# A change to a kernel

A Trainium2 kernel in Tile for eight cores. Each change is traced through the code before it is run; then its result is given, and at the end why.

## The inputs

From the reference program:

~~~python
D_MODEL = 1024
BATCH = 1
SEQ = 256
DEPTH = 2
CHUNK = 64
N_MIXERS = 2
N_HEADS_A = 16
HEAD_DIM_A = D_MODEL // N_HEADS_A
LEFT_CHUNKS = 8
BAND = (LEFT_CHUNKS + 1) * CHUNK
REL_CLIP = 128
N_HEADS_B = 16
HEAD_DIM_B = D_MODEL // N_HEADS_B
SB_BLOCK = 128
D_FF = 2816
ALPHA = (2.0 * DEPTH) ** 0.25
BETA = (8.0 * DEPTH) ** -0.25
LN_EPS = 1e-5
N_A_LAYERS = (DEPTH + N_MIXERS - 1) // N_MIXERS
N_B_LAYERS = DEPTH // N_MIXERS
kernel_name = "hybrid_chunked_relbias_stickbreaking_macaron_deepnorm"
_drawn_inputs = setup_float32
def setup_float32(seed: int = 0) -> dict:
    key = jax.random.key(0)
    ks = jax.random.split(key, 16)
    d_sc = D_MODEL ** -0.5
    f_sc = D_FF ** -0.5
    x = jax.random.normal(ks[0], (BATCH, SEQ, D_MODEL), jnp.float32)
    def qkv_weights(k, n):
        kq, kk, kv = jax.random.split(k, 3)
        wq = jax.random.normal(kq, (n, D_MODEL, D_MODEL), jnp.float32) * d_sc
        wk = jax.random.normal(kk, (n, D_MODEL, D_MODEL), jnp.float32) * d_sc
        wv = jax.random.normal(kv, (n, D_MODEL, D_MODEL), jnp.float32) * (d_sc * BETA)
        return jnp.concatenate([wq, wk, wv], axis=-1)
    w_qkv_a = qkv_weights(ks[1], N_A_LAYERS)
    w_o_a = jax.random.normal(ks[2], (N_A_LAYERS, D_MODEL, D_MODEL), jnp.float32) * (d_sc * BETA)
    rel_bias = jax.random.normal(ks[3], (2 * REL_CLIP + 1, N_HEADS_A), jnp.float32) * 0.5
    w_qkv_b = qkv_weights(ks[4], N_B_LAYERS)
    w_o_b = jax.random.normal(ks[5], (N_B_LAYERS, D_MODEL, D_MODEL), jnp.float32) * (d_sc * BETA)
    ffn_w_gate = jax.random.normal(ks[6], (DEPTH, 2, D_MODEL, D_FF), jnp.float32) * d_sc
    ffn_w_up = jax.random.normal(ks[7], (DEPTH, 2, D_MODEL, D_FF), jnp.float32) * d_sc
    ffn_w_down = jax.random.normal(ks[8], (DEPTH, 2, D_FF, D_MODEL), jnp.float32) * (f_sc * BETA)
    ln_g = 1.0 + 0.02 * jax.random.normal(ks[9], (DEPTH, 3, D_MODEL), jnp.float32)
    ln_b = 0.02 * jax.random.normal(ks[10], (DEPTH, 3, D_MODEL), jnp.float32)
    return {"x": x, "w_qkv_a": w_qkv_a, "w_o_a": w_o_a, "rel_bias": rel_bias,
            "w_qkv_b": w_qkv_b, "w_o_b": w_o_b, "ffn_w_gate": ffn_w_gate,
            "ffn_w_up": ffn_w_up, "ffn_w_down": ffn_w_down, "ln_g": ln_g, "ln_b": ln_b}
def setup_float32(seed=0):
    import zlib
    import numpy as np
    out = dict(_drawn_inputs(seed))
    spreads = {}
    factors = {'rel_bias': 4.443}
    for name, (base, spread) in spreads.items():
        noise = np.random.default_rng([zlib.crc32(name.encode()), seed]).standard_normal(out[name].shape)
        drawn = base * np.exp(spread * noise) if base else spread * noise
        out[name] = __import__('jax').numpy.asarray(drawn.astype(out[name].dtype))
    for name, factor in factors.items():
        out[name] = (out[name] * factor).astype(out[name].dtype)
    return out
def setup_inputs():
    return {k: jnp.asarray(v).astype(jnp.bfloat16) for k, v in setup_float32(0).items()}
~~~

## The kernel

This version passes the check below.

~~~python
import concourse.bass as bass
from concourse import mybir
BF = mybir.dt.bfloat16
F32 = mybir.dt.float32
F32R = mybir.dt.float32r
AF = mybir.ActivationFunctionType
ALU = mybir.AluOpType
AX = mybir.AxisListType
R8 = ("core_a", "core_b", "hbm")
D, S, DFF = 1024, 256, 2816
DT = D // 128
HALF = 128
NS = {"f": [(0, 0, 512, 512), (1, 0, 256, 512), (1, 256, 256, 513)],
      "a": [(0, 0, 256, 512), (0, 256, 256, 513), (1, 0, 256, 512), (1, 256, 256, 513)],
      "last": [(q, 0, 256, 256) for q in range(4)]}
PW = {"f": 512, "a": 512, "last": 256}
OUTS = ((0, 512), (512, 512))
OWN = 16
FC = DFF // 8
FT = [0, 128, FC - 128]
ALPHA = 4.0 ** 0.25
EPS = 1e-5
NEG = -1.0e30
RANGE = 2.0 ** 64
CAP = 44.4
def input_shard_spec():
    return {
        "w_o_a": (None, R8, None),
        "w_o_b": (None, R8, None),
        "rel_bias": (None, R8),
        "ffn_w_gate": (None, None, None, R8),
        "ffn_w_up": (None, None, None, R8),
        "ffn_w_down": (None, None, R8, None),
    }
def kernel(tc, ins, outs):
    nc = tc.nc
    x, out = ins["x"], outs[0]
    from contextlib import ExitStack
    with ExitStack() as ctx:
        const = ctx.enter_context(tc.sbuf_pool(name="const", bufs=1))
        wpool = ctx.enter_context(tc.sbuf_pool(name="weights", bufs=1))
        xch = ctx.enter_context(tc.sbuf_pool(name="xch", bufs=1))
        sb = ctx.enter_context(tc.sbuf_pool(name="sb", bufs=2))
        pmm = ctx.enter_context(tc.psum_pool(name="pmm", bufs=4))
        pdn = ctx.enter_context(tc.psum_pool(name="pdn", bufs=2))
        pln = ctx.enter_context(tc.psum_pool(name="pln", bufs=2))
        pid = nc.sync.partition_id()
        xt = const.tile([128, 2, D], BF, name="xt")
        xo = const.tile([2 * OWN, D], BF, name="xo")
        gbt = const.tile([96, 128], BF, name="gbt")
        tb = const.tile([128, 2, 2], BF, name="tb")
        tb2 = const.tile([1, 2], BF, name="tb2")
        wg, wu, wd = {}, {}, {}
        for i in range(2):
            for j in range(2):
                wg[i, j] = wpool.tile([128, DT, FC], BF, name=f"wg{i}{j}")
                wu[i, j] = wpool.tile([128, DT, FC], BF, name=f"wu{i}{j}")
                wd[i, j] = wpool.tile([128, 3, D], BF, name=f"wd{i}{j}")
        wqkv = [wpool.tile([128, DT, 3, 128], BF, name=f"wqkv{i}") for i in range(2)]
        wo = [wpool.tile([128, 1, D], BF, name=f"wo{i}") for i in range(2)]
        def ld_gate(i, j, k0, k1):
            return nc.sync.dma_start(out=wg[i, j][:, k0:k1, :], in_=ins["ffn_w_gate"][i, j].rearrange("(k p) f -> p k f", p=128)[:, k0:k1, :])
        def ld_up(i, j, k0, k1):
            return nc.sync.dma_start(out=wu[i, j][:, k0:k1, :], in_=ins["ffn_w_up"][i, j].rearrange("(k p) f -> p k f", p=128)[:, k0:k1, :])
        def ld_down(i, j, part=None):
            src = ins["ffn_w_down"][i, j]
            r = []
            if part != 1:
                for k in range(2):
                    r.append(nc.sync.dma_start(out=wd[i, j][:, k, :], in_=src[k * 128:(k + 1) * 128, :]))
            if part != 0:
                r.append(nc.sync.dma_start(out=wd[i, j][32:128, 2, :], in_=src[256:352, :]))
            return tuple(r)
        def ld_qkv(i, c, k0=0, k1=DT):
            w = ins["w_qkv_a" if i == 0 else "w_qkv_b"][0]
            return nc.sync.dma_start(
                out=wqkv[i][:, k0:k1, c, :],
                in_=w.rearrange("(k p) f -> p k f", p=128)[:, k0:k1, bass.ds(pid * 128 + c * D, 128)])
        def ld_row(dst, name):
            base = ins[name][1, 2, :]
            src = bass.AP(tensor=base.tensor, offset=base.offset, ap=[[128, DT], [0, OWN], [1, 128]])
            return nc.sync.dma_start(out=dst[:], in_=src)
        def ld_wo(i):
            return nc.sync.dma_start(out=wo[i][:, 0, :], in_=ins["w_o_a" if i == 0 else "w_o_b"][0])
        nc.sync.dma_start(out=xt[:, 0, :], in_=x[0, 0:128, :])
        ld_gate(0, 0, 0, 4)
        ld_gate(0, 0, 4, 8)
        nc.sync.dma_start(out=xt[:, 1, :], in_=x[0, 128:256, :])
        for h in range(2):
            nc.sync.dma_start(out=xo[h * OWN:(h + 1) * OWN, :], in_=x[0, bass.ds(pid * OWN + h * HALF, OWN), :])
        ld_up(0, 0, 0, 4)
        ld_up(0, 0, 4, 8)
        nc.scalar.dma_start(out=tb[:], in_=ins["rel_bias"][0:256, :].rearrange("(c p) h -> p c h", p=128))
        nc.scalar.dma_start(out=tb2[:], in_=ins["rel_bias"][256:257, :])
        ld_down(0, 0)
        nc.sync.dma_start(out=gbt[0:48, :], in_=ins["ln_g"].rearrange("i j (k p) -> (i j k) p", p=128))
        nc.sync.dma_start(out=gbt[48:96, :], in_=ins["ln_b"].rearrange("i j (k p) -> (i j k) p", p=128))
        ident = const.tile([128, 128], BF, name="ident")
        nc.gpsimd.memset(ident[:], 0.0)
        nc.gpsimd.affine_select(out=ident[:], in_=ident[:], compare_op=ALU.not_equal, fill=1.0, base=0,
                                pattern=[[-1, 128]], channel_multiplier=1)
        antij = const.tile([128, 128], BF, name="antij")
        nc.gpsimd.memset(antij[:], 0.0)
        nc.gpsimd.affine_select(out=antij[:], in_=antij[:], compare_op=ALU.not_equal, fill=1.0, base=-127,
                                pattern=[[1, 128]], channel_multiplier=1)
        nc.scalar.preload_act_table_set("natural_log_exp_and_others")
        irange = const.tile([128, 1], F32, name="irange")
        identr = const.tile([128, 128], F32R, name="identr")
        oner = const.tile([128, 128], F32R, name="oner")
        unit = const.tile([128, 1], F32, name="unit")
        negm = const.tile([128, 128], BF, name="negm")
        ones = const.tile([128, 128], BF, name="ones")
        one1 = const.tile([1, 128], BF, name="one1")
        identf = const.tile([32, 32], F32, name="identf")
        self_ = const.tile([128, OWN], F32, name="self")
        sel = const.tile([128, OWN], BF, name="sel")
        nsel8 = const.tile([128, DT, OWN], BF, name="nsel8")
        warm = const.tile([128, 512], BF, name="warm")
        selw = const.tile([128, 240], BF, name="selw")
        same = const.tile([128, 128], F32R, name="same")
        grow = const.tile([128, 128], BF, name="grow")
        brow = const.tile([128, 128], BF, name="brow")
        ntrif = const.tile([128, 2, 128], F32, name="ntrif")
        ntri = const.tile([128, 2, 128], F32R, name="ntri")
        nc.gpsimd.memset(ntrif[:], -1.0)
        nc.gpsimd.affine_select(out=ntrif[:, 0, :], in_=ntrif[:, 0, :], compare_op=ALU.is_ge, fill=0.0, base=0,
                                pattern=[[-1, 128]], channel_multiplier=1)
        def constants():
            nc.vector.memset(warm[:], 0.0)
            nc.vector.memset(irange[:], 1.0 / RANGE)
            nc.scalar.activation(unit[:], irange[:], AF.Ln)
            nc.scalar.activation(unit[:], unit[:], AF.Exp, scale=-1.0)
            nc.gpsimd.memset(wd[0, 0][0:32, 2, :], 0.0)
            nc.gpsimd.memset(negm[:], 0.0)
            nc.gpsimd.affine_select(out=negm[:], in_=negm[:], compare_op=ALU.is_gt, fill=NEG, base=0,
                                    pattern=[[-1, 128]], channel_multiplier=1)
            nc.gpsimd.tensor_copy(identr[:], ident[:])
            nc.gpsimd.tensor_scalar_mul(oner[:], ntrif[:, 1, :], -1.0)
            nc.gpsimd.tensor_copy(ntri[:], ntrif[:])
            for ij in ((0, 1), (1, 0), (1, 1)):
                nc.gpsimd.memset(wd[ij][0:32, 2, :], 0.0)
            nc.vector.memset(ones[:], 1.0 / D)
            nc.vector.memset(one1[:], 1.0)
            nc.vector.tensor_copy(identf[:], ident[0:32, 0:32])
            nc.vector.tensor_reduce(out=self_[:], in_=ident[:].rearrange("p (r t) -> p t r", r=8), axis=AX.X, op=ALU.add)
            nc.vector.tensor_copy(sel[:], self_[:])
            nc.vector.tensor_scalar_mul(nsel8[:], self_[:].unsqueeze(1).to_broadcast([128, DT, OWN]), -1.0 / D)
            nc.gpsimd.memset(selw[:], 0.0)
            nc.gpsimd.tensor_copy(selw[:, 112:128], self_[:])
            nc.gpsimd.tensor_scalar_mul(same[:], nsel8[:].rearrange("p k t -> p (k t)"), -1.0)
        xT0 = [const.tile([128, DT, HALF], BF, name=f"xT0{h}") for h in range(2)]
        def load_xT(h):
            for n in range(2):
                tp = pdn.tile([128, 4, HALF], BF, name="tp", tag="dn")
                for k in range(4):
                    nc.tensor.transpose(tp[:, k, :], xt[:, h, (n * 4 + k) * 128:(n * 4 + k + 1) * 128], ident[:])
                (nc.scalar.copy if n else nc.vector.tensor_copy)(xT0[h][:, n * 4:(n + 1) * 4, :], tp[:])
        def warm_up(n):
            wp = pdn.tile([128, 512], F32, name="wp", tag="dn")
            for _ in range(n):
                nc.tensor.matmul(wp[:], warm[:, 0:128], warm[:], start=True, stop=True)
        gb = const.tile([128, 96], F32, name="gb")
        mbs = const.tile([128, 6], F32, name="mbs")
        bc = const.tile([128, 48], F32, name="bc")
        bbf = const.tile([128, 48], BF, name="bbf")
        def load_ln_consts():
            gp = pln.tile([128, 96], BF, name="gp", tag="ln")
            nc.tensor.transpose(gp[:], gbt[:], ident[0:96, 0:96])
            nc.vector.tensor_copy(gb[:], gp[:])
            nc.vector.tensor_copy(bbf[:], gb[:, 48:96])
        def setup_ln_consts():
            bp = pln.tile([128, 48], F32, name="bp", tag="ln")
            nc.tensor.matmul(bp[:], ones[:], bbf[:], start=True, stop=True)
            nc.vector.tensor_reduce(out=mbs[:], in_=bp[:].rearrange("p (l k) -> p l k", l=6), axis=AX.X, op=ALU.add)
            nc.vector.tensor_tensor(out=bc[:].rearrange("p (l k) -> p l k", l=6), in0=gb[:, 48:96].rearrange("p (l k) -> p l k", l=6),
                                    in1=mbs[:].unsqueeze(2).to_broadcast([128, 6, DT]), op=ALU.subtract)
        ax = {}
        def setup_residual():
            xm = const.tile([2 * OWN, 1], F32, name="xm")
            xj = const.tile([2 * OWN, D], BF, name="xj")
            with nc.allow_low_precision(reason="only the sum is used, and it is float32"):
                nc.vector.tensor_scalar(xj[:], xo[:], -1.0 / D, None, op0=ALU.mult, op1=ALU.add, accum_out=xm[:])
            xd = const.tile([2 * OWN, 2 * OWN], F32R, name="xd")
            nc.vector.tensor_scalar_mul(xd[:], identf[:], xm[:])
            yield
            xp = pln.tile([128, DT, 2 * OWN], F32, name="xp", tag="ln")
            nc.tensor.matmul(xp[:], oner[0:2 * OWN, :], xd[:].unsqueeze(1).to_broadcast([2 * OWN, DT, 2 * OWN]), start=True, stop=False, skip_group_check=True)
            for k in range(DT):
                nc.tensor.matmul(xp[:, k, :], xo[:, k * 128:(k + 1) * 128], ident[0:2 * OWN, 0:2 * OWN], start=False, stop=True, skip_group_check=True)
            yield
            for h in range(2):
                ax[h] = sb.tile([128, DT, OWN], F32R, name=f"ax{h}")
                nc.vector.tensor_scalar_mul(ax[h][:], xp[:, :, h * OWN:(h + 1) * OWN], ALPHA)
        scr = nc.dram_tensor("relscr", [2, 384], BF)
        biasF = const.tile([128, 2, 256], BF, name="biasF")
        def setup_unit():
            nc.vector.reciprocal(unit[:], unit[:])
        def setup_bias():
            rp = pln.tile([2, 384], F32, name="rp", tag="ln")
            nc.tensor.matmul(rp[:, 256:384], tb[:, 0, :], antij[:], start=True, stop=True)
            nc.tensor.matmul(rp[:, 128:256], tb[:, 1, :], antij[:], start=True, stop=True)
            nc.tensor.matmul(rp[:, 0:128], tb2[:], one1[:], start=True, stop=True)
            rb = const.tile([2, 384], BF, name="rb")
            nc.vector.tensor_copy(rb[:], rp[:])
            nc.sync.dma_start(out=scr[:, :], in_=rb[:])
            ld_qkv(0, 0)
            ld_qkv(0, 1, 0, 4)
        def ld_bias():
            base = scr[0, :]
            src = bass.AP(tensor=base.tensor, offset=base.offset, ap=[[1, 128], [384, 2], [1, 256]])
            return nc.sync.dma_start(out=biasF[:], in_=src)
        NL = 6
        plan = [("f", 0, 0), ("a", 0), ("f", 0, 1), ("f", 1, 0), ("a", 1), ("f", 1, 1)]
        def way(l, h):
            return "last" if (l, h) == (NL - 1, 1) else plan[l][0]
        recv = {(l, h): [xch.tile([128, PW[way(l, h)] + 2], BF, name=f"recv{l}{h}{n}") for n in range(D // PW[way(l, h)])]
                for l in range(NL) for h in range(2)}
        full = {(l, h): [xch.tile([128, 8, DT // 2, OWN], BF, name=f"full{l}{h}{n}") for n in range(2)] for l in range(NL - 1) for h in range(2)}
        outf = {h: [xch.tile([128, cw // 128, 128], BF, name=f"outf{h}{n}") for n, (_, cw) in enumerate(OUTS)] for h in range(2)}
        shared = [t[:] for p in list(recv.values()) + list(full.values()) + list(outf.values()) for t in p]
        cc = ctx.enter_context(tc.collective(replica_groups=[list(range(8))], shared_outs=shared, sems=8 * NL + 2))
        sems = iter(cc.sems)
        pending = []
        def load_behind(ins):
            if ins is not None and pending:
                for f in pending.pop(0):
                    r = f()
                    for d in (r if isinstance(r, tuple) else (r,)):
                        tc.add_manual_dep(d.ins, ins.ins.name,
                                          mybir.DependencyInfo(mybir.DependencyClass.Sync, mybir.DependencyReason.DATA),
                                          reason="load behind exchange")
        def exchange(dst, src, behind, **kw):
            s = next(sems)
            inc = cc.remote_dma_broadcast_einops(dst, src, remote_sem=s, **kw)
            cc.wait_inc(s, inc, acquire=[dst], expected_ns=1600)
            load_behind(behind)
        def xk(l, h, k):
            if l == 0:
                return xT0[h][:, k, :].rearrange("p (r t) -> p r t", r=8)
            return full[l - 1, h][k // 4][:, :, k % 4, :]
        parts = {(n, h): [const.tile([128, 514], BF, name=f"part{n}{h}{q}") for q in range(2)] for n in range(2) for h in range(2)}
        for p in parts.values():
            nc.gpsimd.memset(p[0][:, 513:514], 0.0)
        lastp = [const.tile([128, 258], BF, name=f"lastp{q}") for q in range(4)]
        for p in lastp:
            nc.gpsimd.memset(p[:, 257:258], 0.0)
        def scatter(l, h, lhs_list, w, scale):
            nk = len(lhs_list)
            pieces = NS[way(l, h)]
            pw = PW[way(l, h)]
            mine = lastp if way(l, h) == "last" else parts[l % 2, h]
            ps = {}
            def mms(n, ks):
                q, c0, cw, _ = pieces[n]
                if ks[0] == 0:
                    on_dve = n % 2 == 1
                    ps[n] = (pmm if on_dve else pdn).tile([128, cw], F32, name="dn", tag="mm" if on_dve else "dn")
                for kk in ks:
                    nc.tensor.matmul(ps[n][:], lhs_list[kk], w[:, kk, q * pw + c0:q * pw + c0 + cw], start=(kk == 0), stop=(kk == nk - 1))
            def evac(n):
                q, c0, cw, ca = pieces[n]
                acc = mine[q][:, ca:ca + 1]
                with nc.allow_low_precision(reason="the engine sums in float32; the sums are rounded once, as the rows are"):
                    if n % 2 == 1 or cw < pieces[0][2]:
                        return nc.vector.tensor_scalar(mine[q][:, c0:c0 + cw], ps[n][:], scale, None, op0=ALU.mult, op1=ALU.add, accum_out=acc)
                    return nc.scalar.activation(mine[q][:, c0:c0 + cw], ps[n][:], AF.Copy, scale=scale, accum_out=acc)
            def send(q, behind):
                exchange(recv[l, h][q][:], mine[q][:], behind, rearrange="R (S t) f -> S (R t) f")
            if way(l, h) == "last":
                for n in range(4):
                    mms(n, [0])
                for n in range(4):
                    mms(n, range(1, nk))
                    evac(n)
                    send(n, None)
                    if n == 1:
                        yield
                return
            if nk > 1:
                if (l, h) == (0, 0):
                    mms(0, range(nk - 1))
                    mms(1, [0])
                else:
                    for kk in range(nk - 1):
                        for n in range(3 if kk == 0 else 2):
                            mms(n, [kk])
                mms(0, [nk - 1])
                evac(0)
                send(0, None)
                mms(1, range(1 if (l, h) == (0, 0) else nk - 1, nk))
                evac(1)
                yield
                mms(2, range((l, h) != (0, 0), nk))
                send(1, evac(2))
            else:
                for n in range(len(pieces)):
                    mms(n, [0])
                    done = evac(n)
                    if n == 1:
                        send(0, None)
                        yield
                send(1, done)
        def ffn(l, h, i, j):
            hT = sb.tile([128, 3, HALF], BF, name="hT")
            sg = sb.tile([128, 3, HALF], F32, name="sg")
            def mm(t, w, f, n, k0=0, k1=DT):
                for k in range(k0, k1):
                    nc.tensor.matmul(t[:, n, :].rearrange("p (r t) -> p r t", r=8), w[i, j][:, k, FT[f]:FT[f] + 128], xk(l, h, k),
                                     start=(k == 0 and n == 0), stop=(k == DT - 1), skip_group_check=True)
            s01, s2 = sg[:, 0:2, :], sg[:, 2, :]
            def exp(a, src):
                nc.scalar.activation(a, src, AF.Exp, scale=-1.0)
            def log(a):
                nc.scalar.activation(a, a, AF.Ln, scale=1.0 / RANGE, bias=1.0 / RANGE)
            def sigmoid(a):
                nc.scalar.activation(a, a, AF.Exp, scale=-1.0)
            def mul(a, b, c):
                nc.vector.tensor_tensor(out=a, in0=b, in1=c, op=ALU.mult)
            g01 = pmm.tile([128, 2, HALF], F32, name="g01", tag="mm")
            mm(g01, wg, 0, 0, 0, 4)
            mm(g01, wg, 1, 1, 0, 4)
            yield
            mm(g01, wg, 0, 0, 4, 8)
            mm(g01, wg, 1, 1, 4, 8)
            exp(s01, g01[:])
            log(s01)
            yield
            g2 = pmm.tile([128, 1, HALF], F32, name="g2", tag="mm")
            mm(g2, wg, 2, 0)
            exp(s2, g2[:, 0, :])
            gc = sb.tile([128, HALF], F32, name="gc")
            nc.scalar.copy(gc[:], g2[:, 0, :])
            start = l == 0 and h == 0
            if start:
                sigmoid(s01)
            yield
            if not start:
                sigmoid(s01)
            nc.vector.scalar_tensor_tensor(out=s01, in0=s01, scalar=unit[:], in1=g01[:], op0=ALU.mult, op1=ALU.mult)
            second = l == 0 and h == 1
            u0 = (pdn if second else pln).tile([128, 1, HALF], F32, name="u0", tag="dn" if second else "ln")
            mm(u0, wu, 0, 0, 0, 4)
            if start:
                step(residual)
            mm(u0, wu, 0, 0, 4, 8)
            mul(hT[:, 0, :], sg[:, 0, :], u0[:, 0, :])
            log(s2)
            yield
            u1 = (pdn if start else pmm).tile([128, 1, HALF], F32, name="u1", tag="dn" if start else "mm")
            mm(u1, wu, 1, 0)
            if start:
                step(residual)
            sigmoid(s2)
            nc.gpsimd.tensor_tensor(out=s2, in0=s2, in1=gc[:], op=ALU.mult)
            yield
            u2 = (pdn if start else pmm).tile([128, 1, HALF], F32, name="u2", tag="dn" if start else "mm")
            mm(u2, wu, 2, 0)
            yield
            mul(hT[:, 1, :], sg[:, 1, :], u1[:, 0, :])
            yield
            nc.vector.scalar_tensor_tensor(out=hT[:, 2, :], in0=s2, scalar=unit[:], in1=u2[:, 0, :], op0=ALU.mult, op1=ALU.mult)
            yield
            yield from scatter(l, h, [hT[:, f, :] for f in range(3)], wd[i, j], 0.5)
        kT = [const.tile([128, S], BF, name=f"kT{i}") for i in range(2)]
        vv = [const.tile([128, 2, 128], BF, name=f"vv{i}") for i in range(2)]
        qz = {}
        for h in range(2):
            for hd in range(2):
                qz[h, hd] = const.tile([128, HALF], BF, name=f"qz{h}{hd}")
                nc.gpsimd.memset(qz[h, hd][(1 - hd) * 64:(1 - hd) * 64 + 64, :], 0.0)
        def attn(l, h, i):
            proj = [pmm.tile([128, HALF], F32, name=f"proj{c}", tag="mm") for c in range(3)]
            kTh = kT[i][:, h * HALF:(h + 1) * HALF]
            vT = sb.tile([128, HALF], BF, name="vT")
            def project(c, k0, k1):
                for k in range(k0, k1):
                    nc.tensor.matmul(proj[c][:].rearrange("p (r t) -> p r t", r=8), wqkv[i][:, k, c, :], xk(l, h, k),
                                     start=(k == 0), stop=(k == DT - 1))
            for c, k0 in ((0, 0), (1, 0), (0, 4), (1, 4)):
                project(c, k0, k0 + 4)
            for hd in range(2):
                r = slice(hd * 64, hd * 64 + 64)
                nc.scalar.activation(qz[h, hd][r, :], proj[0][r, :], AF.Copy, scale=0.125)
            nc.vector.tensor_copy(kTh, proj[1][:])
            yield
            nb = h + 1
            nk = HALF * nb
            ss = [pmm.tile([128, 256], F32, name="s0", tag="mm")]
            def mask(s, hd):
                if i == 0:
                    nc.tensor.matmul(s[:, 0:nk], antij[:], biasF[:, hd, 256 - nk:256], start=True, stop=False)
                else:
                    nc.tensor.matmul(s[:, h * 128:(h + 1) * 128], negm[:], ident[:], start=True, stop=False, skip_group_check=True)
            def score(s, hd):
                if i == 0:
                    nc.tensor.matmul(s[:, 0:nk], qz[h, hd][:], kT[i][:, 0:nk], start=False, stop=True)
                else:
                    for b in range(nb):
                        nc.tensor.matmul(s[:, b * 128:(b + 1) * 128], kT[i][:, b * 128:(b + 1) * 128], qz[h, hd][:],
                                         start=False, stop=True, skip_group_check=True)
            between = nb == 2 and i == 0
            ksplit = 4 if between else 6
            project(2, 0, ksplit)
            mask(ss[0], 0)
            ss.append(pmm.tile([128, 256], F32, name="s1", tag="mm"))
            mask(ss[1], 1)
            score(ss[0], 0)
            if not between:
                score(ss[1], 1)
            project(2, ksplit, DT)
            if between:
                score(ss[1], 1)
            (nc.vector.tensor_copy if i else nc.scalar.copy)(vT[:], proj[2][:])
            PT = [sb.tile([128, 2, HALF], BF, name=f"PT{hd}") for hd in range(2)]
            if i == 0:
                P = [sb.tile([128, 256], BF, name=f"P{hd}") for hd in range(2)]
                nm = [sb.tile([128, 1], F32, name=f"nm{hd}") for hd in range(2)]
                sm = [sb.tile([128, 1], F32, name=f"sm{hd}") for hd in range(2)]
                for hd in range(2):
                    nc.vector.tensor_reduce(out=nm[hd][:], in_=ss[hd][:, 0:nk], axis=AX.X, op=ALU.max, negate=True)
                def exp(hd):
                    nc.scalar.activation(P[hd][:, 0:nk], ss[hd][:, 0:nk], AF.Exp, bias=nm[hd][:], accum_out=sm[hd][:])
                exp(0)
            else:
                ez = [sb.tile([128, 256], F32, name=f"ez{hd}") for hd in range(2)]
                es = [sb.tile([128, 256], F32R, name=f"es{hd}") for hd in range(2)]
                for hd in range(2):
                    nc.scalar.activation(ez[hd][:, 0:nk], ss[hd][:, 0:nk], AF.Exp)
                def log1p(hd):
                    nc.scalar.activation(ez[hd][:, 0:nk], ez[hd][:, 0:nk], AF.Ln, bias=1.0)
                log1p(0)
                log1p(1)
            yield
            if i == 0:
                exp(1)
            vp = pmm.tile([128, HALF], BF, name="vp", tag="mm")
            nc.tensor.transpose(vp[:], vT[:], ident[:])
            warm_up(1 + i)
            (nc.scalar.copy if i else nc.vector.tensor_copy)(vv[i][:, h, :], vp[:])
            dg = [sb.tile([128, HALF], F32R, name=f"dg{hd}") for hd in range(2)] if i == 0 else None
            for hd in range(2):
                yield
                if i == 0:
                    if hd == 0:
                        nc.vector.reciprocal(sm[0][:], sm[0][:])
                    nc.vector.tensor_scalar_mul(dg[hd][:], ident[:], sm[hd][:])
                    pt = pmm.tile([128, 2, HALF], BF, name="pt", tag="mm")
                    for b in range(nb):
                        nc.tensor.transpose(pt[:, b, :], P[hd][:, b * 128:(b + 1) * 128], ident[:])
                    (nc.scalar.copy if hd else nc.vector.tensor_copy)(PT[hd][:, 0:nb, :], pt[:, 0:nb, :])
                    if hd == 0:
                        nc.vector.reciprocal(sm[1][:], sm[1][:])
                else:
                    nc.vector.scalar_tensor_tensor(out=es[hd][:, 0:nk], in0=ez[hd][:, 0:nk], scalar=CAP, in1=ss[hd][:, 0:nk], op0=ALU.min, op1=ALU.max)
                    nc.tensor.matmul(ss[hd][:, 0:nk], ntri[:, 0, :], es[hd][:, 0:nk], start=False, stop=(nb == 1), skip_group_check=True)
                    if nb == 2:
                        nc.tensor.matmul(ss[hd][:, 0:128], ntri[:, 1, :], es[hd][:, 128:256], start=False, stop=True, skip_group_check=True)
            if i == 1:
                for hd in range(2):
                    nc.scalar.activation(PT[hd][:, 0:nb, :], ss[hd][:, 0:nk].rearrange("p (b q) -> p b q", b=nb), AF.Exp)
            yield
            oT_ps = pmm.tile([128, HALF], F32, name="oT", tag="mm")
            oT = sb.tile([128, HALF], BF, name="oTs")
            heads = [slice(hd * 64, hd * 64 + 64) for hd in range(2)]
            if i == 0:
                rp = pmm.tile([128, HALF], F32, name="rp", tag="mm")
                rn = sb.tile([128, HALF], F32, name="rn")
                for hd, hp in enumerate(heads):
                    nc.tensor.matmul(rp[hp, :], oner[:, 0:64], dg[hd][:], start=True, stop=True)
                nc.scalar.copy(rn[:], rp[:])
            for hd, hp in enumerate(heads):
                for b in range(nb):
                    nc.tensor.matmul(oT_ps[hp, :], vv[i][:, b, hp], PT[hd][:, b, :], start=(b == 0), stop=(b == nb - 1), skip_group_check=True)
            yield
            if i == 0:
                nc.vector.tensor_tensor(out=oT[:], in0=oT_ps[:], in1=rn[:], op=ALU.mult)
            else:
                nc.vector.tensor_copy(oT[:], oT_ps[:])
            warm_up(1)
            yield
            yield from scatter(l, h, [oT[:]], wo[i], 1.0)
        def bcast_dt(ap):
            return ap.unsqueeze(1).to_broadcast([128, DT, OWN])
        def bcast_t(ap):
            return ap.unsqueeze(2).to_broadcast([128, DT, OWN])
        def norm_last(h):
            l = NL - 1
            yp = pln.tile([128, 128], F32, name="yr", tag="ln")
            nc.tensor.matmul(yp[:], ax[h][:].rearrange("p k t -> p (k t)"), identr[:], start=True, stop=False)
            pieces = NS[way(l, h)]
            kp = PW[way(l, h)] // 128
            for q, r in enumerate(recv[l, h]):
                for k in range(kp):
                    g = q * kp + k
                    nc.tensor.matmul(yp[:], selw[:, 112 - g * OWN:240 - g * OWN], r[:, k * 128:(k + 1) * 128], start=False, stop=False)
                for n, (pq, _, _, ca) in enumerate(pieces):
                    if pq == q:
                        nc.tensor.matmul(yp[:], nsel8[:].rearrange("p k t -> p (k t)"), r[:, ca:ca + 1].to_broadcast([128, 128]),
                                         start=False, stop=(n == len(pieces) - 1))
                if q == len(recv[l, h]) // 2 - 1:
                    yield
            sq = sb.tile([128, 128], BF, name="sq")
            ssq = sb.tile([128, 1], F32R, name="ssq")
            with nc.allow_low_precision(reason="only the sum is used, and it is float32"):
                nc.scalar.activation(sq[:], yp[:], AF.Square, accum_out=ssq[:])
            zg = sb.tile([128, 128], F32, name="zgr")
            yield
            nc.vector.tensor_tensor(out=zg[:], in0=yp[:], in1=grow[:], op=ALU.mult)
            yield
            st = pdn.tile([128, 1], F32, name="str", tag="dn")
            nc.tensor.matmul(st[:], same[:], ssq[:], start=True, stop=True)
            rstd = sb.tile([128, 1], F32, name="rstdr")
            lv = sb.tile([128, 1], F32, name="lvr")
            nc.scalar.activation(lv[:], st[:], AF.Ln, bias=EPS)
            yield
            nc.scalar.activation(rstd[:], lv[:], AF.Exp, scale=-0.5)
            yield
            xr = sb.tile([128, 128], BF, name="xr")
            nc.vector.scalar_tensor_tensor(out=xr[:], in0=zg[:], scalar=rstd[:], in1=brow[:], op0=ALU.mult, op1=ALU.add)
            yield
            for n, (c0, cw) in enumerate(OUTS):
                exchange(outf[h][n][:], xr[c0 // 8:(c0 + cw) // 8, :], None, repeat="R (k t) c -> S (R t) k c", sizes={"t": OWN})
            for n, (c0, cw) in enumerate(OUTS):
                nc.sync.dma_start(out=out[0, h * HALF:(h + 1) * HALF, c0:c0 + cw], in_=outf[h][n][:].rearrange("p k c -> p (k c)"))
        def norm(l, h):
            if l == NL - 1:
                yield from norm_last(h)
                return
            i, j = divmod(l, 3)
            ga = gb[:, l * 8:(l + 1) * 8]
            be = gb[:, 48 + l * 8:48 + (l + 1) * 8]
            lnp = pln.tile([128, DT + 1, OWN], F32, name="lnp", tag="ln")
            yp = lnp[:, 0:DT, :]
            pieces = NS[plan[l][0]]
            nc.tensor.matmul(yp, identr[:], ax[h][:], start=True, stop=False, skip_group_check=True)
            for q in range(2):
                for k in range(q * 4, q * 4 + 4):
                    nc.tensor.matmul(yp[:, k, :], recv[l, h][q][:, (k - q * 4) * 128:(k - q * 4 + 1) * 128], sel[:], start=False, stop=False,
                                     skip_group_check=True)
                for n, (pq, _, _, ca) in enumerate(pieces):
                    if pq == q:
                        nc.tensor.matmul(yp, recv[l, h][q][:, ca:ca + 1].to_broadcast([128, 128]), nsel8[:], start=False,
                                         stop=(n == len(pieces) - 1), skip_group_check=True)
                if q == 0:
                    yield
            zsq = sb.tile([128, DT, OWN], BF, name="zsq")
            nc.scalar.activation(zsq[:], yp, AF.Square)
            zg = sb.tile([128, DT, OWN], F32, name="zg")
            def gain():
                nc.vector.tensor_tensor(out=zg[:], in0=yp, in1=bcast_t(ga), op=ALU.mult)
                zr4 = sb.tile([128, 4, OWN], F32, name="zr4")
                zr2 = sb.tile([128, 2, OWN], F32, name="zr2")
                zr = sb.tile([128, OWN], BF, name="zr")
                nc.gpsimd.tensor_tensor(out=zr4[:], in0=zg[:, 0:4, :], in1=zg[:, 4:8, :], op=ALU.add)
                nc.gpsimd.tensor_tensor(out=zr2[:], in0=zr4[:, 0:2, :], in1=zr4[:, 2:4, :], op=ALU.add)
                nc.gpsimd.tensor_tensor(out=zr[:], in0=zr2[:, 0, :], in1=zr2[:, 1, :], op=ALU.add)
                return zr
            late = (l, h) in ((3, 1), (4, 0))
            yield
            if not late:
                zr = gain()
            yield
            st = pdn.tile([128, OWN], F32, name="st", tag="dn")
            for k in range(DT):
                nc.tensor.matmul(st[:], ones[:], zsq[:, k, :], start=(k == 0), stop=(k == DT - 1))
            rstd = sb.tile([128, OWN], F32, name="rstd")
            lv = sb.tile([128, OWN], F32, name="lv")
            nc.scalar.activation(lv[:], st[:], AF.Ln, bias=EPS)
            yield
            nc.scalar.activation(rstd[:], lv[:], AF.Exp, scale=-0.5)
            yield
            if late:
                zr = gain()
            t = sb.tile([128, DT, OWN], F32, name="t")
            xb = sb.tile([128, DT, OWN], BF, name="xb")
            hv = (slice(0, DT // 2), slice(DT // 2, DT))
            def scaled(v):
                nc.vector.tensor_tensor(out=t[:, v, :], in0=zg[:, v, :], in1=bcast_dt(rstd[:])[:, v, :], op=ALU.mult)
            beside_ffn = plan[l + h][0] == "f"
            scaled(hv[0])
            if not beside_ffn:
                scaled(hv[1])
            yield
            for n, v in enumerate(hv):
                nc.vector.tensor_tensor(out=xb[:, v, :], in0=t[:, v, :], in1=bcast_t(be)[:, v, :], op=ALU.add)
                exchange(full[l, h][n][:], xb[:, v, :], None, repeat="R p k t -> S p R k t")
                if n == 0 and beside_ffn:
                    scaled(hv[1])
                if n == 0:
                    yield
            tc_ = sb.tile([128, DT, OWN], F32, name="tc")
            nc.gpsimd.tensor_tensor(out=tc_[:], in0=t[:], in1=bcast_t(bc[:, l * 8:(l + 1) * 8]), op=ALU.add)
            yield
            sg = lnp[:, DT, :]
            nc.tensor.matmul(sg, ones[:], zr[:], start=True, stop=True, skip_group_check=True)
            yield
            w = sb.tile([128, OWN], F32, name="w")
            nc.vector.scalar_tensor_tensor(out=w[:], in0=sg, scalar=ALPHA, in1=rstd[:], op0=ALU.mult, op1=ALU.mult)
            ax[h] = sb.tile([128, DT, OWN], F32R, name=f"ax{h}")
            nc.vector.scalar_tensor_tensor(out=ax[h][:], in0=tc_[:], scalar=ALPHA, in1=bcast_dt(w[:]),
                                           op0=ALU.mult, op1=ALU.subtract)
        pending.extend([
            [lambda: ld_qkv(0, 2), lambda: ld_qkv(0, 1, 4, 8), ld_bias],
            [lambda: ld_wo(0), lambda: ld_gate(0, 1, 0, 8), lambda: ld_qkv(1, 0, 0, 2)],
            [lambda: ld_up(0, 1, 0, 8), lambda: ld_down(0, 1, 1)],
            [lambda: ld_down(0, 1, 0), lambda: ld_gate(1, 0, 0, 6)],
            [lambda: ld_gate(1, 0, 6, 8), lambda: ld_up(1, 0, 0, 8), lambda: ld_qkv(1, 0, 2, 4)],
            [lambda: ld_down(1, 0), lambda: ld_qkv(1, 0, 4, 8)],
            [lambda: ld_qkv(1, 1), lambda: ld_qkv(1, 2)],
            [lambda: ld_wo(1), lambda: ld_gate(1, 1, 0, 8)],
            [lambda: ld_up(1, 1, 0, 8), lambda: ld_down(1, 1, 1)],
            [lambda: ld_down(1, 1, 0), lambda: ld_row(grow, "ln_g"), lambda: ld_row(brow, "ln_b")],
        ])
        def stage(l, h):
            st = plan[l]
            return ffn(l, h, st[1], st[2]) if st[0] == "f" else attn(l, h, st[1])
        def step(g):
            if g is not None:
                next(g, None)
        def steps(g, n):
            for _ in range(n):
                step(g)
        with tc.manual_schedule(engines={mybir.EngineType.PE, mybir.EngineType.Activation, mybir.EngineType.DVE, mybir.EngineType.Pool}):
            constants()
            warm_up(5)
            load_xT(0)
            setup_bias()
            a, b = stage(0, 0), stage(0, 1)
            steps(a, 2)
            load_xT(1)
            setup_unit()
            steps(a, 1)
            residual = setup_residual()
            step(residual)
            steps(b, 2)
            steps(a, 8)
            steps(b, 1)
            load_ln_consts()
            def stages():
                for l in range(NL):
                    for h in range(2):
                        if (l, h) == (0, 0):
                            continue
                        yield l, h, b if (l, h) == (0, 1) else stage(l, h)
            other = norm(0, 0)
            first = True
            todo = list(stages())
            for idx, (l, h, cur) in enumerate(todo):
                kind = plan[l][0]
                if first:
                    seq = "clc nnn c nn c c nnn c n c n"
                elif kind == "f":
                    seq = "c c c nnn c n c n c n c n c n c n c n"
                    if l == NL - 1 and h == 1:
                        seq = "c c c nnn c n c n c c c c c n n"
                elif plan[l][1] == 0:
                    seq = "c c n n c c n n n c c n n n c c n c n"
                else:
                    seq = "c c n n c n n c n c n n c n c c n c n"
                for ch in seq:
                    if ch == "c":
                        step(cur)
                    elif ch == "n":
                        step(other)
                    elif ch == "l":
                        setup_ln_consts()
                first = False
                other = norm(l, h)
                if (l, h) == (NL - 1, 0):
                    nc.sync.keepalive_nop([nc.sync.lower_ap(t[:]) for p in list(recv.values())[:-2] + list(full.values())[:-1] for t in p])
                if (l, h) == (0, 1):
                    nc.vector.memset(biasF[64:128, :, 192:256], NEG)
            nc.sync.keepalive_nop([nc.sync.lower_ap(a) for a in [t[:] for t in list(wg.values()) + list(wu.values())
                                  + list(wd.values()) + wqkv + wo + [grow, brow] + full[NL - 2, 1] + recv[NL - 1, 0] + outf[0]]])
            steps(other, 8)
            nc.sync.keepalive_nop([nc.sync.lower_ap(a) for a in [t[:] for t in recv[NL - 1, 1] + outf[1]] + [out[0, 0:HALF, :]]])
~~~

## The check

Each version is built for the chip and then run in the instruction-level simulator with its race detector on. The run must end, and the outputs must be finite and agree with the reference within bounds. A version can fail by a data race, a semaphore race, a deadlock, NaN or inf, wrong values, a read of memory that it has not written, or a refusal by the build. The simulator fills memory that was never written with NaN and refuses most reads of bytes that still belong to an earlier tile. Tile gives a tile its slot at its first write; tiles of one tag take their slots in the order in which the code first writes them, while other ready work may be reordered; a deadlock over slots is found when the kernel is built.

## Change 1, to the kernel above

~~~diff
--- before.py
+++ after.py
@@ -45,8 +45,8 @@
         pdn = ctx.enter_context(tc.psum_pool(name="pdn", bufs=2))
         pln = ctx.enter_context(tc.psum_pool(name="pln", bufs=2))
         pid = nc.sync.partition_id()
+        pidv = nc.vector.partition_id()
         xt = const.tile([128, 2, D], BF, name="xt")
-        xo = const.tile([2 * OWN, D], BF, name="xo")
         gbt = const.tile([96, 128], BF, name="gbt")
         tb = const.tile([128, 2, 2], BF, name="tb")
         tb2 = const.tile([1, 2], BF, name="tb2")
@@ -86,12 +86,10 @@
         ld_gate(0, 0, 0, 4)
         ld_gate(0, 0, 4, 8)
         nc.sync.dma_start(out=xt[:, 1, :], in_=x[0, 128:256, :])
-        for h in range(2):
-            nc.sync.dma_start(out=xo[h * OWN:(h + 1) * OWN, :], in_=x[0, bass.ds(pid * OWN + h * HALF, OWN), :])
         ld_up(0, 0, 0, 4)
         ld_up(0, 0, 4, 8)
-        nc.scalar.dma_start(out=tb[:], in_=ins["rel_bias"][0:256, :].rearrange("(c p) h -> p c h", p=128))
-        nc.scalar.dma_start(out=tb2[:], in_=ins["rel_bias"][256:257, :])
+        nc.sync.dma_start(out=tb[:], in_=ins["rel_bias"][0:256, :].rearrange("(c p) h -> p c h", p=128))
+        nc.sync.dma_start(out=tb2[:], in_=ins["rel_bias"][256:257, :])
         ld_down(0, 0)
         nc.sync.dma_start(out=gbt[0:48, :], in_=ins["ln_g"].rearrange("i j (k p) -> (i j k) p", p=128))
         nc.sync.dma_start(out=gbt[48:96, :], in_=ins["ln_b"].rearrange("i j (k p) -> (i j k) p", p=128))
@@ -175,36 +173,36 @@
             nc.vector.tensor_tensor(out=bc[:].rearrange("p (l k) -> p l k", l=6), in0=gb[:, 48:96].rearrange("p (l k) -> p l k", l=6),
                                     in1=mbs[:].unsqueeze(2).to_broadcast([128, 6, DT]), op=ALU.subtract)
         ax = {}
+        def bcast_dt(ap):
+            return ap.unsqueeze(1).to_broadcast([128, DT, OWN])
         def setup_residual():
-            xm = const.tile([2 * OWN, 1], F32, name="xm")
-            xj = const.tile([2 * OWN, D], BF, name="xj")
-            with nc.allow_low_precision(reason="only the sum is used, and it is float32"):
-                nc.vector.tensor_scalar(xj[:], xo[:], -1.0 / D, None, op0=ALU.mult, op1=ALU.add, accum_out=xm[:])
-            xd = const.tile([2 * OWN, 2 * OWN], F32R, name="xd")
-            nc.vector.tensor_scalar_mul(xd[:], identf[:], xm[:])
-            yield
-            xp = pln.tile([128, DT, 2 * OWN], F32, name="xp", tag="ln")
-            nc.tensor.matmul(xp[:], oner[0:2 * OWN, :], xd[:].unsqueeze(1).to_broadcast([2 * OWN, DT, 2 * OWN]), start=True, stop=False, skip_group_check=True)
-            for k in range(DT):
-                nc.tensor.matmul(xp[:, k, :], xo[:, k * 128:(k + 1) * 128], ident[0:2 * OWN, 0:2 * OWN], start=False, stop=True, skip_group_check=True)
-            yield
+            own = [xT0[h][:, :, bass.ds(pidv * OWN, OWN)] for h in range(2)]
+            xk = const.tile([128, 2, OWN], F32R, name="xk")
+            with nc.allow_low_precision(reason="the engine sums in float32; the sums are rounded once, to the matmul's operands"):
+              for h in range(2):
+                nc.vector.tensor_reduce(out=xk[:, h, :], in_=own[h].rearrange("p k t -> p t k"), axis=AX.X, op=ALU.add)
+            yield
+            xp = pln.tile([128, 2, OWN], F32, name="xp", tag="ln")
+            nc.tensor.matmul(xp[:], oner[:], xk[:], start=True, stop=True)
+            yield
+            xm = const.tile([128, 2, OWN], F32, name="xm")
+            nc.vector.tensor_scalar_mul(xm[:], xp[:], ALPHA / D)
             for h in range(2):
                 ax[h] = sb.tile([128, DT, OWN], F32R, name=f"ax{h}")
-                nc.vector.tensor_scalar_mul(ax[h][:], xp[:, :, h * OWN:(h + 1) * OWN], ALPHA)
+                nc.vector.scalar_tensor_tensor(out=ax[h][:], in0=own[h], scalar=ALPHA, in1=bcast_dt(xm[:, h, :]), op0=ALU.mult, op1=ALU.subtract)
         scr = nc.dram_tensor("relscr", [2, 384], BF)
         biasF = const.tile([128, 2, 256], BF, name="biasF")
         def setup_unit():
             nc.vector.reciprocal(unit[:], unit[:])
         def setup_bias():
-            rp = pln.tile([2, 384], F32, name="rp", tag="ln")
+            rp = pmm.tile([2, 384], F32, name="rp", tag="mm")
             nc.tensor.matmul(rp[:, 256:384], tb[:, 0, :], antij[:], start=True, stop=True)
             nc.tensor.matmul(rp[:, 128:256], tb[:, 1, :], antij[:], start=True, stop=True)
             nc.tensor.matmul(rp[:, 0:128], tb2[:], one1[:], start=True, stop=True)
+            yield
             rb = const.tile([2, 384], BF, name="rb")
             nc.vector.tensor_copy(rb[:], rp[:])
             nc.sync.dma_start(out=scr[:, :], in_=rb[:])
-            ld_qkv(0, 0)
-            ld_qkv(0, 1, 0, 4)
         def ld_bias():
             base = scr[0, :]
             src = bass.AP(tensor=base.tensor, offset=base.offset, ap=[[1, 128], [384, 2], [1, 256]])
@@ -342,6 +340,7 @@
             mm(u0, wu, 0, 0, 0, 4)
             if start:
                 step(residual)
+                step(bias)
             mm(u0, wu, 0, 0, 4, 8)
             mul(hT[:, 0, :], sg[:, 0, :], u0[:, 0, :])
             log(s2)
@@ -479,8 +478,6 @@
             warm_up(1)
             yield
             yield from scatter(l, h, [oT[:]], wo[i], 1.0)
-        def bcast_dt(ap):
-            return ap.unsqueeze(1).to_broadcast([128, DT, OWN])
         def bcast_t(ap):
             return ap.unsqueeze(2).to_broadcast([128, DT, OWN])
         def norm_last(h):
@@ -624,16 +621,20 @@
             constants()
             warm_up(5)
             load_xT(0)
-            setup_bias()
+            ld_qkv(0, 0)
+            ld_qkv(0, 1, 0, 4)
             a, b = stage(0, 0), stage(0, 1)
             steps(a, 2)
             load_xT(1)
             setup_unit()
             steps(a, 1)
             residual = setup_residual()
+            bias = setup_bias()
+            steps(b, 2)
+            steps(a, 5)
             step(residual)
-            steps(b, 2)
-            steps(a, 8)
+            step(bias)
+            steps(a, 3)
             steps(b, 1)
             load_ln_consts()
             def stages():
~~~

### Trace

1. The diff, in order:
   - `pidv = nc.vector.partition_id()` is added and tile `xo` is removed.
   - The two `xo` loads go; `tb` and `tb2` load from `nc.sync` instead of `nc.scalar`.
   - `bcast_dt` moves up.
   - `setup_residual` takes its rows from `xT0` through a register offset, with new tiles `xk`, `xm` and a smaller PSUM `xp` (tag "ln").
   - `setup_bias` becomes a generator, its `rp` moves from pln "ln" to pmm "mm", and its two `ld_qkv` calls leave.
   - `ffn` gains `step(bias)`; the old `bcast_dt` goes.
   - The opening schedule is reordered.

2. Does the new slice name the same tokens? The old `xo` took rows `pid * OWN + h * HALF`, 16 of them. `xT0[h]` is [128, 8, 128], holding feature k*128+p of token h*128+t. `bass.ds(pidv * OWN, OWN)` takes tokens 0..15 on core 0, 48..63 on core 3 and 112..127 on core 7. Those are the same tokens, already in the [p, k, t] layout of `ax`, and the last one ends at 128, inside the axis.

3. Is the arithmetic unchanged? Before, `ax` was ALPHA*(x - mean). Now `xk[p,h,t]` sums 8 features, over "p t k" with axis X being k. `oner` is `ntrif[:, 1, :]` times -1; the `affine_select` touches only plane 0, so `oner` is all 1.0 over 128 rows. With K=128 the matmul gives the sum of 1024 features on every partition. `xm` is that times ALPHA/1024, and `ax` is x*ALPHA - `xm`. The values agree; the transposes copy bf16 exactly, and float32r rounding touches only the small mean and the final `ax`, which was F32R before too.

4. Are the operands legal? The reduce reads SBUF bf16 and writes F32R under `allow_low_precision`. The matmul has F32R on both sides, N=32. `xm` reads one PSUM operand. The `scalar_tensor_tensor` reads two SBUF tensors, both starting at partition 0, so the Trainium skill's VectorE hang rule for inputs in different quadrants does not apply. The register offset is pid*32 bytes, a multiple of the 2-byte element, and moves along the free axis, not across partitions. The register belongs to the engine that uses it, as `pid` belongs to sync.

5. Who writes `xT0[1]` before the reduce? The calls run `load_xT(0)`, `steps(a, 2)`, `load_xT(1)`, `setup_unit()`, `steps(a, 1)`, and only then `residual = setup_residual()`, whose body starts at its first `step`. Half of each `xT0` comes from `nc.scalar.copy` and half from DVE; the tile dependency covers both, since the access is to the named tile. No stale read is found.

6. Count the steps of `a`.
   - Three are done before the generators exist.
   - `steps(b, 2)` writes b's `g01` and runs its exp and log.
   - Then `steps(a, 5)`: step 4 has `u0` k 0..3, residual step 1 (reduces), bias step 1 (`rp` matmuls), `u0` k 4..7. Step 5 has `u1`, then residual step 2 (`xp`). Step 6 has `u2`, steps 7 and 8 the two products.
   - Next come residual step 3 (`xm`, `ax`) and bias step 2 (`rb`, DMA to `scr`).
   - `steps(a, 3)` runs the scatter: step 9, step 10, then nothing.

   The total for `a` is 11, as before. Both names are bound before step 4 uses them.

7. Is `ax[0]` set before `norm(0, 0)` reads it? The generator is first stepped in the "clc nnn" loop, after residual step 3. It is set.

8. Could `ld_bias` read `scr` before its write? `pending.pop(0)` first fires at `send(1, evac(2))` in step 10 of `a`. Bias step 2 precedes that in program order, so the DRAM read is recorded after the write and depends on it. An order on the same SP queue would not be enough by the Trainium skill's DMA page; the recorded dependency on completion is what closes it.

9. Could moving `rp` block pmm, which has four slots? First writes under "mm": `g01`a slot 0, `g2`a slot 1, `g01`b slot 2, `rp` slot 3. Scatter's `dn` for n=1 then needs a free slot; slot 0's last reader is the `s01` product in step 4. `g2`b, b's `u1` and b's `u2` each need a free slot too: slot 1 is last read by `gc`, slot 2 by b's own `s01` product one step before b's `u1`, and slot 3 by the `rb` copy in bias step 2. For each claimant a release stands earlier in each engine's program order.

10. pln, two slots: `u0`a, `xp`, then `gp`, `bp`, `lnp`. `gp` waits for the hT[0] product, `bp` for the `xm` read. Both are earlier. pdn still carries a's `u1`, `u2` and then `dn`, released by the products of steps 7 and 8.

11. Does `rp` between the halves of `u0` disturb an accumulation? `rp` lies in another bank, and `first_mm` clears only its own bank. The three `rp` groups use disjoint columns and each is one matmul, so cleared bits lose no data. `rp` is 384*4 = 1536 bytes, under 2048.

12. Cross-engine waits in the fixed order: DVE runs the `s01` product, the reduces, then the hT[0] product. PE runs the `rp` matmuls, `u0`'s rest, `u1`, `xp`. `xp` waits only on reduces already ahead on DVE, and `rp` waits only on `tb`/`tb2` loads, `antij` and `one1`. SP holds `ld_qkv` before the `scr` write, and `ld_qkv` waits on nothing computed. No cycle results.

13. Removed names: `xo`, `xj`, `xd` have no other reader. The local `xk` in `setup_residual` hides the function only inside that generator. `bcast_dt` is defined before both users. Space shrinks by several KiB.

14. Nothing found fails. The riskiest access is the DVE read of `xT0[h]` at `bass.ds(pidv * OWN, OWN)`; `load_xT(1)` standing before the first residual step, and the 112+16=128 bound, close it. What remains is whether the builder takes that register offset in the reduce. The forecast is that the version passes.

Verdict before the run: it passes the check (chance of passing: 84 in 100).

### Result

The version passed the check.

## Why change 1 passed

A near version deadlocked:

~~~text
concourse.bass_interp.DeadlockException: Deadlock detected!
Tile rp_400 (needed by I-401, InstMatmult from kernel.py::199) is waiting for a slot of tag 'ln' of pool 'pln' (bufs=2); all of that tag's slots are held by u0_393, xp_398.
If the tiles on a line above must be live at the same time, raise bufs= for their tag or give some of them another tag.
Core 0, ins I-402, InstMatmult from kernel.py::200 deadlocked waiting for instruction I-401, InstMatmult from kernel.py::199 to start in instruction I-402
Core 0, ins I-403, InstMatmult from kernel.py::201 deadlocked waiting for instruction I-402, InstMatmult from kernel.py::200 to start in instruction I-403
[cut]
~~~

From that version to this one:

~~~diff
--- before.py
+++ after.py
@@ -196,8 +196,9 @@
             nc.vector.reciprocal(unit[:], unit[:])
         def setup_bias():
-            rp = pln.tile([2, 384], F32, name="rp", tag="ln")
+            rp = pmm.tile([2, 384], F32, name="rp", tag="mm")
             nc.tensor.matmul(rp[:, 256:384], tb[:, 0, :], antij[:], start=True, stop=True)
             nc.tensor.matmul(rp[:, 128:256], tb[:, 1, :], antij[:], start=True, stop=True)
             nc.tensor.matmul(rp[:, 0:128], tb2[:], one1[:], start=True, stop=True)
+            yield
             rb = const.tile([2, 384], BF, name="rb")
             nc.vector.tensor_copy(rb[:], rp[:])
@@ -340,5 +341,5 @@
             if start:
                 step(residual)
-                setup_bias()
+                step(bias)
             mm(u0, wu, 0, 0, 4, 8)
             mul(hT[:, 0, :], sg[:, 0, :], u0[:, 0, :])
@@ -629,7 +630,10 @@
             steps(a, 1)
             residual = setup_residual()
+            bias = setup_bias()
+            steps(b, 2)
+            steps(a, 5)
             step(residual)
-            steps(b, 2)
-            steps(a, 8)
+            step(bias)
+            steps(a, 3)
             steps(b, 1)
             load_ln_consts()
~~~

The easiest place to break was the PSUM slot for `rp`. Its three matmuls sit inside step 4 of `a`, between the two halves of `u0`, whose reader `mul(hT[:, 0, :], ...)` comes after the second half. `rp = pmm.tile([2, 384], F32, name="rp", tag="mm")` gives `rp` the fourth "mm" slot, after `g01` and `g2` of `a` and `g01` of `b`, so it waits for no other tile's release.

In the near version `rp` had tag "ln", and a residual step ran before `steps(b, 2)`. The `step(residual)` inside step 4 was therefore already the one that writes `xp`. The message names both holders: `u0_393, xp_398`.

Under `manual_schedule`, the rest of `u0` stands behind `rp` on the PE. The reader of `xp` stands in the next residual step, behind the `rb` copy on DVE, which reads `rp`. Neither slot could be freed.

The rule, two slots per "ln" tag, comes from the code and the message. Now `xp` is first written in step 5, after the `hT[:, 0, :]` product. The new tag alone, or the later `xp` alone, would likely break the cycle (not run).

The trace in hindsight. The forecast was right. Step 9 decided it, with steps 10 and 12: the "mm" order (`g01`, `g2`, `g01`, `rp`), the two "ln" slots and the PE and DVE orders recount as written. Step 6's total of 11 is 2+1+5+3, against 2+1+8 before. One word is false: step 12 says that `xp` waits only on the reduces, but its matmul also reads `oner`, which the Pool writes in `constants()`; that write waits on nothing in the cycle, so the conclusion stands. Step 14 called the register-offset read the riskiest access, whereas the near run broke on a slot that steps 9 and 10 had closed. The one doubt left open, whether the builder takes that offset in the reduce, is settled by the pass in the simulator; the chip was not run.

To carry over. When a PSUM tile's first write moves between the halves of another tile's accumulation under a fixed engine order, list the live tiles of its tag there and check that one release does not stand behind the new write.
